# A change to a kernel

A Trainium2 kernel in Tile for eight cores. Each change is traced through the code before it is run; then its result is given, and at the end why.

## The inputs

From the reference program:

~~~python
D_MODEL = 1024
BATCH = 1
SEQ = 256
DEPTH = 2
N_HEADS = 16
HEAD_DIM = D_MODEL // N_HEADS
N_MIXERS = 2
DILATED_GROUPS = ((128, 1), (512, 4), (2048, 16))
N_DIL_GROUPS = len(DILATED_GROUPS)
N_KV_HEADS = 4
Q_PER_KV = N_HEADS // N_KV_HEADS
Q_BLOCK = 128
GRID_W = 64
ROPE_THETA = 10000.0
D_FF = (7 * D_MODEL) // 2
N_EXPERTS = 8
TOP_K = 2
N_MOD = 6
EPS = 1e-6
NEG_INF = -1e30
kernel_name = 'hybrid_dilated_axial_moe_encoder'
_drawn_inputs = setup_float32
def setup_float32(seed: int = 0) -> dict:
    key = jax.random.key(0)
    ks = jax.random.split(key, 18)
    f32 = jnp.float32
    D = D_MODEL
    def nrm(k, shape, fan_in):
        return jax.random.normal(k, shape, f32) * (fan_in ** -0.5)
    return {
        'x': jax.random.normal(ks[0], (BATCH, SEQ, D), f32),
        'c': jax.random.normal(ks[1], (BATCH, D), f32),
        'mod_w': nrm(ks[2], (DEPTH, D, N_MOD * D), D),
        'mod_b': 0.02 * jax.random.normal(ks[3], (DEPTH, N_MOD * D), f32),
        'norm_g': 1.0 + 0.02 * jax.random.normal(ks[4], (DEPTH, 4, D), f32),
        'l0_w_in': nrm(ks[5], (D, N_DIL_GROUPS * 3 * D), D),
        'l0_w_out': nrm(ks[6], (D, D), D),
        'l0_ffn_w_gate': nrm(ks[7], (D, D_FF), D),
        'l0_ffn_w_up': nrm(ks[8], (D, D_FF), D),
        'l0_ffn_w_down': nrm(ks[9], (D_FF, D), D_FF),
        'l1_w_in': nrm(ks[10], (D, D + 2 * N_KV_HEADS * HEAD_DIM), D),
        'l1_q_norm_g': 1.0 + 0.02 * jax.random.normal(ks[11], (HEAD_DIM,), f32),
        'l1_k_norm_g': 1.0 + 0.02 * jax.random.normal(ks[12], (HEAD_DIM,), f32),
        'l1_w_out': nrm(ks[13], (D, D), D),
        'l1_router_w': nrm(ks[14], (D, N_EXPERTS), D),
        'l1_exp_w_gate': nrm(ks[15], (N_EXPERTS, D, D_FF), D),
        'l1_exp_w_up': nrm(ks[16], (N_EXPERTS, D, D_FF), D),
        'l1_exp_w_down': nrm(ks[17], (N_EXPERTS, D_FF, D), D_FF),
    }
def setup_float32(seed=0):
    import zlib
    import numpy as np
    out = dict(_drawn_inputs(seed))
    spreads = {}
    factors = {'l1_q_norm_g': 3.654, 'l1_k_norm_g': 3.653}
    for name, (base, spread) in spreads.items():
        noise = np.random.default_rng([zlib.crc32(name.encode()), seed]).standard_normal(out[name].shape)
        drawn = base * np.exp(spread * noise) if base else spread * noise
        out[name] = __import__('jax').numpy.asarray(drawn.astype(out[name].dtype))
    for name, factor in factors.items():
        out[name] = (out[name] * factor).astype(out[name].dtype)
    return out
def setup_inputs():
    return {k: jnp.asarray(v).astype(jnp.bfloat16) for k, v in setup_float32(0).items()}
~~~

## The kernel

This version passes the check below. Parts that the changes do not touch are left out, as marked.

~~~python
import numpy as np
import concourse.bass as bass
from concourse import mybir
F32, F16, BF = mybir.dt.float32, mybir.dt.float16, mybir.dt.bfloat16
AF = mybir.ActivationFunctionType
ALU = mybir.AluOpType
AX = mybir.AxisListType
RG = [list(range(8))]
D, T, DFF, FS = 1024, 256, 3584, 448
EPS = 1e-6
PERM = np.array([2 * (p % 128) + p // 128 for p in range(256)])
def input_shard_spec():
# ... lines 13 to 21 left out
def _tables():
    import ml_dtypes
    bf = ml_dtypes.bfloat16
    ident = np.eye(128, dtype=np.float16)
    dist = np.zeros((2, 128, 512), np.float32)
    for qt in range(2):
        q = PERM[qt * 128:(qt + 1) * 128][:, None]
        for lo, k, win, dil in (
            (0, PERM, 64, 1),
            (256, PERM[qt * 128:(qt + 1) * 128], 256, 4),
            (384, PERM[qt * 128:(qt + 1) * 128], 1024, 16),
        ):
            d = np.abs(q - k[None, :])
            ok = (d <= win) & (d % dil == 0)
            dist[qt, :, lo:lo + len(k)] = np.where(ok, d, 1e30)
    slopes = np.exp2(-8.0 * np.arange(1, 17) / 16).astype(np.float32)
    nsl = np.zeros((8, 128, 2), np.float32)
    sel = np.zeros((8, 128, 2, 32), np.float32)
    for r in range(8):
        nsl[r, :, 0], nsl[r, :, 1] = slopes[2 * r], slopes[2 * r + 1]
        for t in range(32):
            p = 32 * r + t
            sel[r, p % 128, p // 128, t] = 1.0
    half = 16
    freqs = (10000.0 ** (-np.arange(half, dtype=np.float64) / half))
    cs = np.zeros((128, 2, 256), np.float32)
    rot = np.zeros((128, 128), np.float16)
    for p in range(128):
        d = p % 64
        pos = (PERM // 64) if d < 32 else (PERM % 64)
        ang = pos * freqs[d % 16]
        cs[p, 0], cs[p, 1] = np.cos(ang), np.sin(ang)
        if (d % 32) < 16:
# ... lines 55 to 65 stand in the diff
    order_dep = mybir.DependencyInfo(mybir.DependencyClass.NoSync, mybir.DependencyReason.DATA)
    table = {"load": None, "last": None}
    def act(**kw):
        i = nc.scalar.activation(**kw)
        if table["load"] is not None:
            tc.add_manual_dep(i.ins, table["load"].ins.name, order_dep, reason="table")
        table["last"] = i
        return i
    def use_table(name):
        i = nc.scalar.preload_act_table_set(name)
        if table["last"] is not None:
            tc.add_manual_dep(i.ins, table["last"].ins.name, order_dep, reason="table")
        table["load"] = i
    wq = []
    def wdma(out, in_):
        i = nc.sync.dma_start(out=out, in_=in_)
        if len(wq) >= 2:
            tc.add_manual_dep(i.ins, wq[-2].ins.name, sync_dep, reason="pace")
        wq.append(i)
# ... lines 85 to 92 stand in the diff
        def pa(shape, dt=F32):
            return psa.tile(shape, dt, name="pa", tag="pa")
        def pb(shape, dt=F32):
            return psb.tile(shape, dt, name="pb", tag="pb")
        def exchange(out, in_, pattern, gather):
            with tc.collective(replica_groups=RG, shared_outs=[out], sems=1) as cc:
                (recv,) = cc.sems
                kw = {"repeat": pattern} if gather else {"rearrange": pattern}
                inc = cc.remote_dma_broadcast_einops(out, in_, remote_sem=recv, **kw)
                cc.wait_inc(recv, inc, acquire=[out])
        use_table("natural_log_exp_and_others")
        rowsA = cst.tile([128, 128], BF, name="rowsA")
        rowsB = cst.tile([128, 128], BF, name="rowsB")
        ident = cst.tile([128, 128], F16, name="ident_s")
# ... lines 107 to 114 left out
        dist = early[:, 2048:3072].rearrange("p (q n) -> p q n", q=2)
        hT = early[:, 3072:5120].bitcast(F16).rearrange("p (k t) -> p k t", k=8)
        bias = early[:, 5120:9216].bitcast(F32).rearrange("p (h q n) -> p h q n", h=2, q=2)
        nc.scalar.dma_start(out=xb, in_=ins["x"][0].rearrange("(j q) d -> j q d", q=2))
        nc.scalar.dma_start(out=rowsA[0:96, :], in_=ins["mod_b"].rearrange("l (b p) -> (l b) p", p=128))
        nc.scalar.dma_start(out=rowsB[0:64, :], in_=ins["norm_g"].rearrange("l n (k p) -> (l n k) p", p=128))
        for j, nm in enumerate(("l1_q_norm_g", "l1_k_norm_g")):
            for hh in range(2):
                nc.gpsimd.dma_start(out=rowsB[64 + j:65 + j, 64 * hh:64 * hh + 64],
                                    in_=ins[nm].rearrange("(o d) -> o d", o=1))
        win = wts.tile([128, 9, 8, 128], BF, name="win", tag="w")
        wv = ins["l0_w_in"].rearrange("(k p) n -> p k n", p=128)
        for j in (0, 1, 3, 4, 6, 7, 2, 5, 8):
            wdma(win[:, j], wv[:, :, bass.ds(pid * 128 + j * 1024, 128)])
        nc.gpsimd.dma_start(out=dist, in_=dist_d.rearrange("q p n -> p q n"))
        nsl = cst.tile([128, 2], F32, name="nsl_s")
        sel = cst.tile([128, 2, 32], BF, name="sel_s")
        nc.sync.dma_start(out=nsl[:], in_=nsl_d[bass.ds(pid, 1)].rearrange("o p n -> (o p) n"))
        nc.sync.dma_start(out=sel[:], in_=sel_d[bass.ds(pid, 1)].rearrange("o p q n -> (o p) q n"))
        cs = cst.tile([128, 2, 256], F16, name="cs_s")
# ... lines 135 to 140 stand in the diff
        nc.vector.memset(blk1[:], 0.0)
        nc.vector.memset(blk1[0:64, 0:64], 1.0)
# ... lines 143 to 148 stand in the diff
        cT = cst.tile([128, 8], F32, name="cT")
        nc.vector.tensor_copy(cT[:], p[:, 96:104])
        p = pa([128, 104])
        nc.tensor.matmul(p[:, 0:96], lhsT=rowsA[0:96, :], rhs=ident[0:96, 0:96], start=True, stop=True)
        nc.vector.tensor_copy(vA[:, 0:96], p[:, 0:96])
        vB = cst.tile([128, 66], F32, name="vB")
        p = pa([128, 66])
        nc.tensor.matmul(p[:], lhsT=rowsB[0:66, :], rhs=ident[0:66, 0:66], start=True, stop=True)
        nc.vector.tensor_copy(vB[:], p[:])
        ng = lambda l, n: vB[:, (l * 4 + n) * 8:(l * 4 + n) * 8 + 8]
        cact = cst.tile([128, 8], F16, name="cact")
        ex = wrk.tile([128, 8], F32, name="ex")
        act(out=ex[:], in_=cT[:], func=AF.Exp, scale=-1.0)
        nc.vector.tensor_scalar(out=ex[:], in0=ex[:], scalar1=1.0, scalar2=None, op0=ALU.add)
        nc.vector.reciprocal(out=ex[:], in_=ex[:])
        nc.vector.tensor_tensor(out=cact[:], in0=ex[:], in1=cT[:], op=ALU.mult)
        def modmm(w, nb, name):
            ps = pa([128, nb])
# ... lines 167 to 176 left out
        def addmb(src, nb, off, name):
            out = cst.tile([128, nb], F32, name=name)
            nc.vector.tensor_tensor(out=out[:], in0=src[:].rearrange("p r b -> p (r b)"), in1=vA[:, off:off + nb],
                                    op=ALU.add)
            return out
        def scale1(sc, g, name):
            out = cst.tile([128, 8], F32, name=name)
            nc.vector.scalar_tensor_tensor(out=out[:], in0=sc, scalar=1.0, in1=g, op0=ALU.add, op1=ALU.mult)
            return out
        def prod(a, b, name):
            out = cst.tile([128, 8], F32, name=name)
            nc.vector.tensor_tensor(out=out[:], in0=a, in1=b, op=ALU.mult)
            return out
        mv = addmb(m1, 16, 0, "mv1")
        A1 = scale1(mv[:, 8:16], ng(0, 0), "A1")
        B1 = mv[:, 0:8]
# ... lines 193 to 199 stand in the diff
            act(out=ssq[:], in_=ssq[:], func=AF.Exp, scale=-0.5)
            nc.vector.tensor_scalar(out=diag[:, q], in0=ident[:], scalar1=ssq[:], scalar2=None, op0=ALU.mult)
        for kk in range(4):
            ps = pb([128, 2, 256])
            for j in range(2):
                for q in range(2):
                    nc.tensor.matmul(ps[:, j, q * 128:(q + 1) * 128],
                                     lhsT=xb[:, q, (2 * kk + j) * 128:(2 * kk + j + 1) * 128],
                                     rhs=diag[:, q], start=True, stop=True)
            for j in range(2):
                k = 2 * kk + j
                if j:
                    act(out=hT[:, k], in_=ps[:, j], func=AF.Identity, scale=A1[:, k:k + 1],
                                         bias=B1[:, k:k + 1])
# ... lines 214 to 216 left out
        ps = pb([128, 8, 32])
# ... lines 218 to 227 left out
        for g in range(3):
            for j in range(2):
                ps = pa([128, 256])
# ... lines 231 to 234 left out
                else:
                    nc.vector.tensor_copy(qk[:, 1, g], ps[:])
        vt = cst.tile([128, 2, 3, 128], F16, name="vt")
        for q in range(2):
            ps = pa([128, 3, 128])
            for k in range(8):
                nc.tensor.matmul(ps[:], lhsT=hT[:, k, q * 128:(q + 1) * 128], rhs=win[:, 2::3, k, :],
                                 start=(k == 0), stop=(k == 7))
            (nc.vector.tensor_copy if q else nc.scalar.copy)(vt[:, q], ps[:])
        modw1 = wts.tile([128, 8, 512], BF, name="modw1", tag="w")
        mwv = ins["mod_w"].rearrange("l (k p) n -> l p k n", p=128)
        for j in range(2):
            wdma(modw1[:, 4 * j:4 * j + 4], mwv[0, :, 4 * j:4 * j + 4, bass.ds(pid * 512 + 2048, 512)])
        wo0 = wts.tile([128, 8, 1024], BF, name="wo0", tag="w")
# ... lines 249 to 265 stand in the diff
            nc.vector.reciprocal(out=den[:], in_=den[:])
            nc.vector.tensor_scalar(out=P, in0=P, scalar1=den[:], scalar2=None, op0=ALU.mult)
        def pv(P, O, h, q, vs):
            n = len(vs)
            tp = pb([128, n, 128], F16)
            for i in range(n):
                nc.tensor.transpose(tp[:, i], P[:, i * 128:(i + 1) * 128], ident[:])
            pt = wrk.tile([128, 4, 128], F16, name="pt")
            (nc.scalar.copy if h else nc.vector.tensor_copy)(pt[:, 0:n], tp[:])
            for i in range(n):
                nc.tensor.matmul(O[64 * h:64 * h + 64, q * 128:(q + 1) * 128], lhsT=vs[i], rhs=pt[:, i],
                                 start=(i == 0), stop=(i == n - 1), skip_group_check=True)
        O = pb([128, 256])
        for q in range(2):
            for h in range(2):
                hs = slice(64 * h, 64 * h + 64)
                qs = slice(q * 128, q * 128 + 128)
                S = pa([128, 512])
                nc.tensor.matmul(S[:, 0:256], lhsT=qk[hs, 0, 0, qs], rhs=qk[hs, 1, 0, :], start=True, stop=True)
# ... lines 285 to 291 stand in the diff
                P = wrk.tile([128, 512], F16, name="P")
                softmax_finish(ms[:], neg[:], 512, P[:])
# ... lines 294 to 300 stand in the diff
        AA = [[None] * 2, [None] * 2]
        BB = [[None] * 2, [None] * 2]
        GG[0][0] = prod(mv[:, 0:8], ng(0, 1), "GG00")
        BB[0][1] = mv[:, 8:16]
        AA[0][1] = scale1(mv[:, 16:24], ng(0, 2), "AA01")
        GG[0][1] = prod(mv[:, 24:32], ng(0, 3), "GG01")
        def bck(v):
            return v.unsqueeze(2).broadcast_to([128, 8, 32])
        def bct(v):
            return v.unsqueeze(1).broadcast_to([128, 8, 32])
        def rstd(src):
            sq = wrk.tile([128, 8, 32], BF, name="sq")
            act(out=sq[:], in_=src, func=AF.Square)
            ss = pb([128, 32])
            for m in range(8):
                nc.tensor.matmul(ss[:], lhsT=onesb[:], rhs=sq[:, m], start=(m == 0), stop=(m == 7))
            rs = wrk.tile([128, 32], F32, name="rs")
            act(out=rs[:], in_=ss[:], func=AF.Ln, scale=1.0 / D, bias=epst[:])
# ... lines 319 to 339 stand in the diff
            y = pb([128, 8, 32])
            for m in range(8):
                for k in range(8):
                    nc.tensor.matmul(y[:, m], lhsT=wo[:, k, m * 128:(m + 1) * 128], rhs=OT[:, k],
                                     start=(k == 0), stop=(k == 7))
            return y
        y = outproj(oT, wo0, "OT0")
# ... lines 347 to 403 stand in the diff
            ps = pb([128, 2, 256])
            for j in range(2):
# ... lines 406 to 415 stand in the diff
        AA[1][0] = scale1(mv[:, 8:16], ng(1, 0), "AA10")
        GG[1][0] = prod(mv[:, 16:24], ng(1, 1), "GG10")
        BB[1][1] = mv[:, 24:32]
        AA[1][1] = scale1(mv[:, 32:40], ng(1, 2), "AA11")
# ... lines 420 to 428 stand in the diff
            pn = 128 if j == 0 else 64
            ps = pa([128, 256])
            for k in range(8):
                nc.tensor.matmul(ps[:].rearrange("p (r t) -> p r t", r=8),
                                 lhsT=l1w[:, k, 128 * j:128 * j + 128], rhs=H[:, :, k, :],
                                 start=(k == 0), stop=(k == 7))
            if j:
                nc.scalar.copy(vT[64:128], ps[64:128])
            sq = wrk.tile([128, 256], BF, name="sq1")
            act(out=sq[0:pn], in_=ps[0:pn], func=AF.Square)
            qg = wrk.tile([128, 256], F16, name="qg")
            nc.vector.tensor_scalar(out=qg[0:pn], in0=ps[0:pn], scalar1=vB[0:pn, 64 + j:65 + j], scalar2=None,
                                    op0=ALU.mult)
            ss = pb([128, 256])
            nc.tensor.matmul(ss[0:pn], lhsT=blk1[0:pn, 0:pn], rhs=sq[0:pn], start=True, stop=True)
            rs = wrk.tile([128, 256], F32, name="rs1")
            act(out=rs[0:pn], in_=ss[0:pn], func=AF.Ln, scale=1.0 / 64, bias=epst[0:pn])
# ... lines 446 to 454 stand in the diff
        k2 = cst.tile([128, 256], F16, name="k2")
        nc.vector.tensor_copy(k2[0:64], qkr[0:64, 1])
        nc.scalar.copy(k2[64:128], qkr[0:64, 1])
        v1 = cst.tile([128, 2, 64], F16, name="v1")
        ps = pa([128, 2, 64], F16)
        for q in range(2):
            nc.tensor.transpose(ps[:, q], vT[64:128, q * 128:(q + 1) * 128], ident[64:128, 64:128])
        nc.vector.tensor_copy(v1[:], ps[:])
        O = pb([128, 256])
        for q in range(2):
            for h in range(2):
                hs = slice(64 * h, 64 * h + 64)
                S = pa([128, 256])
                nc.tensor.matmul(S[:], lhsT=qkr[hs, 0, q * 128:(q + 1) * 128], rhs=k2[hs, :], start=True, stop=True)
                neg = wrk.tile([128, 1], F32, name="neg")
                nc.vector.tensor_reduce(out=neg[:], in_=S[:], axis=AX.X, op=ALU.max, negate=True)
                nc.vector.tensor_scalar(out=neg[:], in0=neg[:], scalar1=0.125, scalar2=None, op0=ALU.mult)
                P = wrk.tile([128, 512], F16, name="P")
                den = wrk.tile([128, 1], F32, name="den")
                act(out=P[:, 0:256], in_=S[:], func=AF.Exp, scale=0.125, bias=neg[:], accum_out=den[:])
                nc.vector.reciprocal(out=den[:], in_=den[:])
                nc.vector.tensor_scalar(out=P[:, 0:256], in0=P[:, 0:256], scalar1=den[:], scalar2=None, op0=ALU.mult)
                pv(P, O, h, q, [v1[:, 0], v1[:, 1]])
        oT = cst.tile([128, 256], F16, name="oT1")
# ... lines 479 to 541 stand in the diff
                nc.tensor.matmul(ps[:, i * 128:(i + 1) * 128], lhsT=xo[:, 4 * j + i], rhs=ident[:], start=True, stop=True)
            (nc.scalar.copy if j else nc.vector.tensor_copy)(rows[:, j * 512:(j + 1) * 512], ps[:])
        allx = wts.tile([32, 8, 1024], BF, name="allx", tag="w")
        exchange(allx[:], rows[:], "R p f -> S p R f", True)
        ov = outs[0][0].rearrange("(r t q) d -> q t r d", q=2, t=32)
        for q in range(2):
            (nc.scalar if q else nc.sync).dma_start(out=ov[q], in_=allx[:, 4 * q:4 * q + 4, :])
~~~

## The check

Each version is built for the chip and then run in the instruction-level simulator with its race detector on. The run must end, and the outputs must be finite and agree with the reference within bounds. A version can fail by a data race, a semaphore race, a deadlock, NaN or inf, wrong values, a read of memory that it has not written, or a refusal by the build. The simulator fills memory that was never written with NaN and refuses most reads of bytes that still belong to an earlier tile. Tile gives a tile its slot at its first write; tiles of one tag take their slots in the order in which the code first writes them, while other ready work may be reordered; a deadlock over slots is found when the kernel is built. The race detector takes semaphore waits and drains, with what follows from them, as order. Queue order serves between TensorE's matmuls and transposes, except in the row-tile case below; on another engine it does not order a compute instruction's write after an earlier compute instruction's read, whatever the distance. It also counts as data races, when nothing orders them, two engines on one PSUM bank and 32-partition quadrant, reads included; two matmuls from different row tiles of one tiling mode into one bank and quadrant; and two Pool instructions in which different Q7 cores both read or both write the same 16 partitions, the cores being counted from each operand's start partition. A wait on an engine's compute instruction covers its earlier compute instructions. Most reads of SBUF or PSUM bytes last written under another tensor's name are refused, padding included.

## Change 1, to the kernel above

~~~diff
--- before.py
+++ after.py
@@ -55,11 +55,14 @@
             rot[p + 16, p] = -1.0
         else:
             rot[p - 16, p] = 1.0
-    return ident, dist.astype(bf), nsl, sel.astype(bf), cs.astype(np.float16), rot
+    tri = np.zeros((128, 640), np.float16)
+    tri[:, 0:128] = np.triu(np.ones((128, 128)))
+    tri[:, 128:640] = np.arange(1, 513)[None, :]
+    return ident, dist.astype(bf), nsl, sel.astype(bf), cs.astype(np.float16), rot, tri
 def kernel(tc, ins, outs):
     nc = tc.nc
-    ident_d, dist_d, nsl_d, sel_d, cs_d, rot_d = [
-        nc.inline_tensor(a, name=n) for a, n in zip(_tables(), ("ident", "dist", "nsl", "sel", "cs", "rot"))
+    ident_d, dist_d, nsl_d, sel_d, cs_d, rot_d, tri_d = [
+        nc.inline_tensor(a, name=n) for a, n in zip(_tables(), ("ident", "dist", "nsl", "sel", "cs", "rot", "tri"))
     ]
     pid = nc.sync.partition_id()
     sync_dep = mybir.DependencyInfo(mybir.DependencyClass.Sync, mybir.DependencyReason.DATA)
@@ -85,8 +88,9 @@
         return i
     with (
         tc.sbuf_pool(name="cst", bufs=1) as cst,
-        tc.sbuf_pool(name="wts", bufs=6) as wts,
+        tc.sbuf_pool(name="wts", bufs=7) as wts,
         tc.sbuf_pool(name="wrk", bufs=2) as wrk,
+        tc.sbuf_pool(name="wrk3", bufs=3) as wrk3,
         tc.psum_pool(name="psa", bufs=4) as psa,
         tc.psum_pool(name="psb", bufs=4) as psb,
     ):
@@ -135,6 +139,13 @@
         rot = cst.tile([128, 128], F16, name="rot_s")
         nc.gpsimd.dma_start(out=cs[:], in_=cs_d[:, :, :])
         nc.gpsimd.dma_start(out=rot[:], in_=rot_d[:, :])
+        tri = cst.tile([128, 640], F16, name="tri_s")
+        nc.gpsimd.dma_start(out=tri[:], in_=tri_d[:, :])
+        iota = tri[:, 128:640]
+        rw = cst.tile([128, 8, 8], BF, name="rw")
+        nc.gpsimd.dma_start(out=rw[:], in_=ins["l1_router_w"].rearrange("(k p) e -> p k e", p=128))
+        rem = cst.tile([128, 4, 1024], BF, name="rem")
+        big = cst.tile([128, 6144], BF, name="big")
         onesb = cst.tile([128, 128], BF, name="onesb")
         nc.vector.memset(onesb[:], 1.0)
         blk1 = cst.tile([128, 128], BF, name="blk1")
@@ -143,6 +154,10 @@
         nc.vector.memset(blk1[64:128, 64:128], 1.0)
         epst = cst.tile([128, 1], F32, name="epst")
         nc.vector.memset(epst[:], EPS)
+        ones16 = cst.tile([128, 128], F16, name="ones16")
+        nc.vector.memset(ones16[:], 1.0)
+        identb = cst.tile([128, 128], BF, name="identb")
+        nc.vector.tensor_copy(identb[:], ident[:])
         vA = cst.tile([128, 104], F32, name="vA")
         p = pa([128, 104])
         nc.tensor.matmul(p[:, 96:104], lhsT=rowsA[96:104, :], rhs=ident[96:104, 96:104], start=True, stop=True)
@@ -193,7 +208,7 @@
         xT = cst.tile([128, 8, 32], F32, name="xT")
         diag = cst.tile([128, 2, 128], F16, name="diag")
         for q in range(2):
-            junk = wrk.tile([128, 1024], BF, name="junk")
+            junk = wrk.tile([128, 1024], BF, name="junk", tag="ms")
             ssq = wrk.tile([128, 1], F32, name="ssq")
             act(out=junk[:], in_=xb[:, q], func=AF.Square, accum_out=ssq[:])
             act(out=ssq[:], in_=ssq[:], func=AF.Ln, scale=1.0 / D, bias=epst[:])
@@ -249,17 +264,18 @@
         for j in range(4):
             wdma(wo0[:, 2 * j:2 * j + 2],
                  ins["l0_w_out"].rearrange("(k p) n -> p k n", p=128)[:, 2 * j:2 * j + 2])
-        def load_ffn(g, u, d, name):
-            t = wts.tile([128, 11264], BF, name=name, tag="w")
-            gu = t[:, 0:7168].rearrange("p (k j f) -> p k j f", k=8, j=2)
-            dn = t[:, 7168:11264].rearrange("p (c n) -> p c n", c=4)
+        def load_ffn(g, u, d, name, slot, half):
+            t = wts.tile([128, 10240], BF, name=name, tag="w")
+            gu = t[:, 0:7168].rearrange("p (k f) -> p k f", k=8)
+            dn = t[:, 7168:10240].rearrange("p (c n) -> p c n", c=3)
             for hf in range(2):
                 for j, src in enumerate((g, u)):
-                    wdma(gu[:, 4 * hf:4 * hf + 4, j], src.rearrange("(k p) f -> p k f", p=128)[:, 4 * hf:4 * hf + 4])
-            wdma(dn[:, 0:2], d[0:256].rearrange("(c p) n -> p c n", p=128))
-            wdma(dn[:, 2], d[256:384])
-            wdma(dn[0:64, 3], d[384:448])
-            return gu, dn
+                    wdma(gu[:, 4 * hf:4 * hf + 4, 448 * j:448 * j + 448],
+                         src.rearrange("(k p) f -> p k f", p=128)[:, 4 * hf:4 * hf + 4])
+            wdma(dn, d[0:384].rearrange("(c p) n -> p c n", p=128))
+            r = rem[64 * half:64 * half + 64, slot]
+            wdma(r, d[384:448])
+            return gu, dn, r
         def softmax_finish(src, neg, n, P):
             den = wrk.tile([128, 1], F32, name="den")
             act(out=P, in_=src, func=AF.Exp, scale=-1.0, bias=neg, accum_out=den[:])
@@ -285,7 +301,7 @@
                 for g in (1, 2):
                     nc.tensor.matmul(S[:, 128 + 128 * g:256 + 128 * g], lhsT=qk[hs, 0, g, qs], rhs=qk[hs, 1, g, qs],
                                      start=True, stop=True)
-                ms = wrk.tile([128, 512], F32, name="ms")
+                ms = wrk.tile([128, 512], F32, name="ms", tag="ms")
                 neg = wrk.tile([128, 1], F32, name="neg")
                 nc.vector.tensor_tensor_reduce(out=ms[:], in0=S[:], in1=bias[:, h, q], scale=-1.0, scalar=3.0e38,
                                                op0=ALU.add, op1=ALU.min, accum_out=neg[:])
@@ -294,7 +310,7 @@
                 pv(P, O, h, q, [vt[:, 0, 0, hs], vt[:, 1, 0, hs], vt[:, q, 1, hs], vt[:, q, 2, hs]])
         oT = cst.tile([128, 256], F16, name="oT0")
         nc.vector.tensor_copy(oT[:], O[:])
-        gu0, dn0 = load_ffn(ins["l0_ffn_w_gate"], ins["l0_ffn_w_up"], ins["l0_ffn_w_down"], "ffn0")
+        gu0, dn0, rem0 = load_ffn(ins["l0_ffn_w_gate"], ins["l0_ffn_w_up"], ins["l0_ffn_w_down"], "ffn0", 3, 0)
         m2 = modmm(modw1, 4, "m2")
         mv = addmb(m2, 32, 16, "mv2")
         GG = [[None] * 2, [None] * 2]
@@ -319,21 +335,24 @@
             act(out=rs[:], in_=rs[:], func=AF.Exp, scale=-0.5)
             return rs
         def residual(yps, gg):
-            t = wrk.tile([128, 8, 32], F32, name="rt")
+            t = wrk.tile([128, 8, 32], F32, name="rt", tag="rt")
             nc.vector.tensor_tensor(out=t[:], in0=yps, in1=bck(gg), op=ALU.mult)
             rs = rstd(yps)
             nc.vector.tensor_tensor(out=t[:], in0=t[:], in1=bct(rs[:]), op=ALU.mult)
             nc.vector.tensor_tensor(out=xT[:], in0=xT[:], in1=t[:], op=ALU.add)
-        def modulate_gather(a, b, name):
-            u = wrk.tile([128, 8, 32], F32, name="u")
+        def modulated(a, b, name):
+            u = wrk.tile([128, 8, 32], F32, name="u", tag="u")
             nc.vector.tensor_tensor(out=u[:], in0=xT[:], in1=bck(a), op=ALU.mult)
             rs = rstd(xT[:])
             nc.vector.tensor_tensor(out=u[:], in0=u[:], in1=bct(rs[:]), op=ALU.mult)
             h = cst.tile([128, 8, 32], F16, name=name + "l")
             nc.vector.tensor_tensor(out=h[:], in0=u[:], in1=bck(b), op=ALU.add)
-            H = cst.tile([128, 8, 8, 32], F16, name=name, tag="H")
-            exchange(H[:], h[:], "R p k t -> S p R k t", True)
-            return H
+            return h
+        Hv = big[:, 0:2048].bitcast(F16).rearrange("p (r k t) -> p r k t", r=8, k=8)
+        def modulate_gather(a, b, name):
+            h = modulated(a, b, name)
+            exchange(Hv, h[:], "R p k t -> S p R k t", True)
+            return Hv
         def outproj(oT, wo, name):
             OT = cst.tile([128, 8, 32], F16, name=name)
             exchange(OT[:], oT[:].rearrange("p (s t) -> p s t", s=8), "R p S t -> S p R t", False)
@@ -347,57 +366,63 @@
         residual(y[:], GG[0][0][:])
         H = modulate_gather(AA[0][1][:], BB[0][1], "H0")
         use_table("silu_and_others")
-        l1w = wts.tile([128, 8, 256], BF, name="l1w", tag="w")
+        mid = wts.tile([128, 8192], BF, name="mid", tag="w")
+        l1w = mid[:, 0:2048].rearrange("p (k n) -> p k n", k=8)
+        modw2 = mid[:, 2048:8192].rearrange("p (k n) -> p k n", k=8)
         l1v = ins["l1_w_in"].rearrange("(k p) n -> p k n", p=128)
         wdma(l1w[:, :, 0:128], l1v[:, :, bass.ds(pid * 128, 128)])
         pid2 = nc.sync.snap(pid // 2)
         wdma(l1w[:, :, 128:192], l1v[:, :, bass.ds(pid2 * 64 + 1024, 64)])
         wdma(l1w[:, :, 192:256], l1v[:, :, bass.ds(pid2 * 64 + 1280, 64)])
-        modw2 = wts.tile([128, 8, 768], BF, name="modw2", tag="w")
         for j in range(4):
             wdma(modw2[:, 2 * j:2 * j + 2], mwv[1, :, 2 * j:2 * j + 2, bass.ds(pid * 768, 768)])
         wo1 = wts.tile([128, 8, 1024], BF, name="wo1", tag="w")
         for j in range(4):
             wdma(wo1[:, 2 * j:2 * j + 2],
                  ins["l1_w_out"].rearrange("(k p) n -> p k n", p=128)[:, 2 * j:2 * j + 2])
-        def gate_up(H, gu, at, gb=None):
-            for f in range(4):
-                if f < 3:
-                    ps = pa([128, 2, 256])
-                    for j in range(2):
-                        for k in range(8):
-                            nc.tensor.matmul(ps[:, j].rearrange("p (r t) -> p r t", r=8),
-                                             lhsT=gu[:, k, j, f * 128:(f + 1) * 128], rhs=H[:, :, k, :],
-                                             start=(k == 0), stop=(k == 7))
-                    g_, u_, pn = ps[:, 0], ps[:, 1], 128
-                else:
-                    ps = pa([128, 256])
-                    for k in range(8):
-                        for j in range(2):
-                            nc.tensor.matmul(ps[64 * j:64 * j + 64].rearrange("p (r t) -> p r t", r=8),
-                                             lhsT=gu[:, k, j, 384:448], rhs=H[:, :, k, :],
-                                             start=(k == 0), stop=(k == 7), skip_group_check=True)
-                    g_, u_, pn = ps[0:64], ps[64:128], 64
-                s = wrk.tile([128, 256], F16, name="s")
-                act(out=s[0:pn], in_=g_, func=AF.Silu)
-                nc.vector.tensor_tensor(out=at[0:pn, f], in0=s[0:pn], in1=u_, op=ALU.mult)
-                if gb is not None:
-                    nc.gpsimd.tensor_tensor(out=at[0:pn, f], in0=at[0:pn, f], in1=gb[0:pn], op=ALU.mult)
-        def reduce_scatter(yps, name):
-            yb = cst.tile([128, 8, 8, 32], F16, name=name + "b", tag="yb")
+        def gate_up(gu, rhs, at, half, s, bank, pe=None, ac=None):
+            pe = pe or (lambda a: a.rearrange("p (r t) -> p r t", r=8))
+            ac = ac or (lambda a: a)
+            ch = []
+            for c in range(7):
+                if c % 2 == 0:
+                    ps = bank(c // 2)
+                ch.append(ps[:, c % 2])
+                o = pe(ch[c])
+                for k in range(8):
+                    r = rhs(k)
+                    nc.tensor.matmul(o, lhsT=gu[:, k, c * 128:(c + 1) * 128], rhs=r, start=(k == 0), stop=(k == 7))
+                if c < 4:
+                    pn = 128 if c < 3 else 64
+                    act(out=ac(s[0:pn, c]), in_=ac(ch[c][0:pn]), func=AF.Silu)
+            for f0 in range(0, 448, 64):
+                c, lo = f0 // 128, f0 % 128
+                u, ul = 3 + (f0 + 64) // 128, (f0 + 64) % 128
+                ol = 64 * half if c == 3 else lo
+                nc.vector.tensor_tensor(out=at[ol:ol + 64, c], in0=s[lo:lo + 64, c], in1=ch[u][ul:ul + 64],
+                                        op=ALU.mult)
+        def reduce_scatter(yps, halves=False):
+            yb = big[:, 2048:4096].bitcast(F16).rearrange("p (s m t) -> p s m t", s=8, m=8)
             for i in range(4):
                 for j in range(2):
-                    (nc.scalar.copy if j else nc.vector.tensor_copy)(
-                        yb[:, :, 2 * i + j, :], yps[i][:, j].rearrange("p (s t) -> p s t", s=8))
-            yr = cst.tile([128, 8, 256], F16, name=name + "r", tag="yr")
-            exchange(yr[:], yb[:].rearrange("p s m t -> p s (m t)"), "R p S f -> S p R f", False)
+                    src, dst = yps[i][:, j], yb[:, :, 2 * i + j, :]
+                    if halves:
+                        src = src.rearrange("p (h s t) -> p s h t", h=2, s=8)
+                        dst = dst.rearrange("p s (h t) -> p s h t", h=2)
+                    else:
+                        src = src.rearrange("p (s t) -> p s t", s=8)
+                    (nc.scalar.copy if j else nc.vector.tensor_copy)(dst, src)
+            yr = big[:, 4096:6144].bitcast(F16).rearrange("p (r f) -> p r f", r=8)
+            exchange(yr, yb.rearrange("p s m t -> p s (m t)"), "R p S f -> S p R f", False)
             y = pa([128, 8, 32])
             for r in range(8):
                 nc.tensor.matmul(y[:].rearrange("p m t -> p (m t)"), lhsT=ident[:], rhs=yr[:, r],
                                  start=(r == 0), stop=(r == 7))
             return y
-        at = wrk.tile([128, 4, 256], F16, name="at")
-        gate_up(H, gu0, at)
+        sv = [cst.tile([128, 4, 256], BF, name=f"sv{i}") for i in range(2)]
+        nc.gpsimd.memset(sv[1][:], 0.0)
+        at = wrk.tile([128, 4, 256], BF, name="at", tag="ms")
+        gate_up(gu0, lambda k: H[:, :, k, :], at, 0, sv[0], lambda i: pa([128, 2, 256]))
         use_table("natural_log_exp_and_others")
         yps = []
         for i in range(4):
@@ -406,10 +431,11 @@
                 m = 2 * i + j
                 for f in range(4):
                     pn = 128 if f < 3 else 64
-                    nc.tensor.matmul(ps[:, j], lhsT=dn0[0:pn, f, m * 128:(m + 1) * 128], rhs=at[0:pn, f],
+                    w = dn0[:, f] if f < 3 else rem0
+                    nc.tensor.matmul(ps[:, j], lhsT=w[:, m * 128:(m + 1) * 128], rhs=at[0:pn, f],
                                      start=(f == 0), stop=(f == 3))
             yps.append(ps)
-        y = reduce_scatter(yps, "y0")
+        y = reduce_scatter(yps)
         m3 = modmm(modw2, 6, "m3")
         mv = addmb(m3, 48, 48, "mv3")
         BB[1][0] = mv[:, 0:8]
@@ -420,9 +446,20 @@
         GG[1][1] = prod(mv[:, 40:48], ng(1, 3), "GG11")
         residual(y[:], GG[0][1][:])
         H = modulate_gather(AA[1][0][:], BB[1][0], "H1")
-        experts = []
-        for e in range(3):
-            experts.append(load_ffn(ins["l1_exp_w_gate"][e], ins["l1_exp_w_up"][e], ins["l1_exp_w_down"][e], f"e{e}"))
+        def load_expert(e):
+            return load_ffn(ins["l1_exp_w_gate"][e], ins["l1_exp_w_up"][e], ins["l1_exp_w_down"][e], f"e{e}", e // 2, e % 2)
+        experts = [load_expert(e) for e in range(4)]
+        mw = wts.tile([128, 10240], BF, name="moe", tag="w")
+        htok = mw[:, 0:2048].rearrange("p (h f) -> p h f", h=2)
+        he = [mw[:, 2048 + 2048 * i:4096 + 2048 * i].rearrange("p (k n) -> p k n", k=8) for i in range(2)]
+        av = [mw[:, 6144 + 1024 * i:7168 + 1024 * i].rearrange("p (c n) -> p c n", c=4) for i in range(2)]
+        ohg = mw[:, 8192:9216].bitcast(F16).rearrange("p (h s) -> p h s", h=2)
+        gt = mw[:, 9216:10240].rearrange("p (j t) -> p j t", j=4)
+        ysl = mw[:, 0:4096].rearrange("p (j f) -> p j f", j=4)
+        for i in range(2):
+            nc.gpsimd.memset(av[i][64 - 64 * i:128 - 64 * i, 3], 0.0)
+        for e in range(4, 6):
+            experts.append(load_expert(e))
         qkr = cst.tile([128, 2, 256], F16, name="qkr")
         vT = cst.tile([128, 256], F16, name="vT")
         for j in range(2):
@@ -446,9 +483,9 @@
             act(out=rs[0:pn], in_=rs[0:pn], func=AF.Exp, scale=-0.5)
             rq = pb([128, 256])
             nc.tensor.matmul(rq[0:pn], lhsT=rot[0:pn, 0:pn], rhs=qg[0:pn], start=True, stop=True)
-            t1 = wrk.tile([128, 256], F32, name="t1")
+            t1 = wrk.tile([128, 256], F32, name="t1", tag="rt")
             nc.vector.tensor_tensor(out=t1[0:pn], in0=qg[0:pn], in1=cs[0:pn, 0], op=ALU.mult)
-            t2 = wrk.tile([128, 256], F32, name="t2")
+            t2 = wrk.tile([128, 256], F32, name="t2", tag="u")
             nc.vector.tensor_tensor(out=t2[0:pn], in0=rq[0:pn], in1=cs[0:pn, 1], op=ALU.mult)
             nc.vector.tensor_tensor(out=t1[0:pn], in0=t1[0:pn], in1=t2[0:pn], op=ALU.add)
             nc.vector.tensor_tensor(out=qkr[0:pn, j], in0=t1[0:pn], in1=rs[0:pn], op=ALU.mult)
@@ -479,63 +516,189 @@
         nc.vector.tensor_copy(oT[:], O[:])
         y = outproj(oT, wo1, "OT1")
         residual(y[:], GG[1][0][:])
-        H = modulate_gather(AA[1][1][:], BB[1][1], "H2")
-        rw = cst.tile([128, 8, 8], BF, name="rw")
-        nc.gpsimd.dma_start(out=rw[:], in_=ins["l1_router_w"].rearrange("(k p) e -> p k e", p=128))
-        gat = cst.tile([128, 2, 8], F16, name="gat")
-        id32 = cst.tile([8, 8], F32, name="id32")
-        nc.vector.tensor_copy(id32[:], ident[0:8, 0:8])
-        lt = pa([8, 256])
+        h2 = modulated(AA[1][1][:], BB[1][1], "H2")
+        tr = pa([32, 1024], F16)
         for k in range(8):
-            nc.tensor.matmul(lt[:].rearrange("p (r t) -> p r t", r=8), lhsT=rw[:, k], rhs=H[:, :, k, :],
-                             start=(k == 0), stop=(k == 7))
-        lts = cst.tile([8, 256], F32, name="lts")
-        nc.vector.tensor_copy(lts[:], lt[:])
-        for q in range(2):
-            lg = pa([128, 8])
-            nc.tensor.matmul(lg[:], lhsT=lts[:, q * 128:(q + 1) * 128], rhs=id32[:], start=True, stop=True)
-            top = wrk.tile([128, 8], F32, name="top")
-            nc.vector.max(out=top[:], in_=lg[:])
-            msk = wrk.tile([128, 8], F32, name="msk")
-            nc.vector.tensor_scalar(out=msk[:], in0=lg[:], scalar1=top[:, 1:2], scalar2=None, op0=ALU.is_ge)
-            neg = wrk.tile([128, 1], F32, name="neg")
-            nc.vector.tensor_scalar(out=neg[:], in0=top[:, 0:1], scalar1=-1.0, scalar2=None, op0=ALU.mult)
-            el = wrk.tile([128, 8], F32, name="el")
-            act(out=el[:], in_=lg[:], func=AF.Exp, bias=neg[:])
-            den = wrk.tile([128, 1], F32, name="den")
-            nc.vector.tensor_tensor(out=el[:], in0=el[:], in1=msk[:], op=ALU.mult)
-            nc.vector.tensor_reduce(out=den[:], in_=el[:], axis=AX.X, op=ALU.add)
-            nc.vector.reciprocal(out=den[:], in_=den[:])
-            nc.vector.tensor_scalar(out=gat[:, q], in0=el[:], scalar1=den[:], scalar2=None, op0=ALU.mult)
-        ones16 = cst.tile([128, 128], F16, name="ones16")
-        nc.vector.memset(ones16[:], 1.0)
+            nc.tensor.transpose(tr[:, k * 128:(k + 1) * 128], h2[:, k], ident[:])
+        lg = pb([32, 8])
+        for k in range(8):
+            nc.tensor.matmul(lg[:], lhsT=h2[:, k], rhs=rw[:, k], start=(k == 0), stop=(k == 7))
+        own = cst.tile([32, 1024], BF, name="own", tag="rows")
+        nc.scalar.copy(own[:, 0:512], tr[:, 0:512])
+        nc.vector.tensor_copy(own[:, 512:1024], tr[:, 512:1024])
+        pay = cst.tile([32, 32], F16, name="pay")
+        top = wrk.tile([32, 8], F32, name="top")
+        nc.vector.max(out=top[:], in_=lg[:])
+        idx = wrk.tile([32, 8], mybir.dt.uint32, name="idx")
+        nc.vector.max_index(out=idx[:], in_max=top[:], in_values=lg[:])
+        neg = wrk.tile([32, 1], F32, name="neg2")
+        nc.vector.tensor_scalar(out=neg[:], in0=top[:, 0:1], scalar1=-1.0, scalar2=None, op0=ALU.mult)
+        el = wrk.tile([32, 8], F32, name="el")
+        act(out=el[:], in_=lg[:], func=AF.Exp, bias=neg[:])
+        idf = wrk.tile([32, 2], F32, name="idf")
+        nc.vector.tensor_scalar(out=idf[:], in0=idx[:, 0:2], scalar1=1.0, scalar2=None, op0=ALU.add)
+        i8 = iota[0:32, 0:8]
+        m1_ = wrk.tile([32, 8], F32, name="m1_")
+        nc.vector.tensor_scalar(out=m1_[:], in0=i8, scalar1=idf[:, 0:1], scalar2=None, op0=ALU.is_equal)
+        nc.vector.scalar_tensor_tensor(out=pay[:, 0:8], in0=i8, scalar=idf[:, 1:2], in1=m1_[:], op0=ALU.is_equal,
+                                       op1=ALU.add)
+        nc.vector.memset(pay[:, 8:9], 0.0)
+        nc.vector.tensor_tensor_scan(out=pay[:, 9:17], data0=iota[0:32, 0:1].broadcast_to([32, 8]), data1=pay[:, 0:8],
+                                     initial=0.0, op0=ALU.mult, op1=ALU.add)
+        den = wrk.tile([32, 1], F32, name="den2")
+        nc.vector.tensor_tensor_reduce(out=el[:], in0=el[:], in1=pay[:, 0:8], scale=1.0, scalar=0.0, op0=ALU.mult,
+                                       op1=ALU.add, accum_out=den[:])
+        nc.vector.reciprocal(out=den[:], in_=den[:])
+        nc.vector.tensor_scalar(out=pay[:, 16:24], in0=el[:], scalar1=den[:], scalar2=None, op0=ALU.mult)
+        route = cst.tile([128, 2, 24], F16, name="route")
+        with tc.collective(replica_groups=RG, shared_outs=[htok, route[:]], sems=2) as cc:
+            s0, s1 = cc.sems
+            pat, sz = "R (h p) f -> S (R p) h f", {"h": 2, "p": 16}
+            n0 = cc.remote_dma_broadcast_einops(htok, own[:], remote_sem=s0, repeat=pat, sizes=sz)
+            n1 = cc.remote_dma_broadcast_einops(route[:], pay[:, 0:24], remote_sem=s1, repeat=pat, sizes=sz)
+            cc.wait_inc(s1, n1, acquire=[route[:]])
+            cc.wait_inc(s0, n0, acquire=[htok])
         use_table("silu_and_others")
-        yps = [pb([128, 2, 256]) for _ in range(4)]
+        msk = route[:, :, 0:8]
+        rp = pa([128, 4, 8])
+        rank, cnt, off = rp[:, 0:2], rp[:, 2], rp[:, 3]
+        nc.tensor.matmul(rp[:, 2:4].rearrange("p a e -> p (a e)"), lhsT=ones16[:], rhs=route[:, 0, 0:16], start=True,
+                         stop=False)
+        nc.tensor.matmul(rp[:, 2:4].rearrange("p a e -> p (a e)"), lhsT=ones16[:], rhs=route[:, 1, 0:16], start=False,
+                         stop=True)
+        nc.tensor.matmul(rank[:, 0], lhsT=tri[:, 0:128], rhs=route[:, 0, 0:8], start=True, stop=True)
+        nc.tensor.matmul(rank[:, 1], lhsT=ones16[:], rhs=route[:, 0, 0:8], start=True, stop=False)
+        nc.tensor.matmul(rank[:, 1], lhsT=tri[:, 0:128], rhs=route[:, 1, 0:8], start=False, stop=True)
+        ints = cst.tile([1, 16], mybir.dt.int32, name="ints")
+        nc.vector.tensor_scalar(out=ints[:], in0=rp[0:1, 2:4].rearrange("p a e -> p (a e)"), scalar1=0.0,
+                                scalar2=None, op0=ALU.max)
+        nc.vector.tensor_scalar(out=ints[:, 0:8], in0=rp[0:1, 2], scalar1=1.0, scalar2=None, op0=ALU.max)
+        rm = cst.tile([128, 2, 8], F32, name="rm")
+        nc.vector.tensor_tensor(out=rm[:], in0=rank, in1=msk, op=ALU.mult)
+        def onehot(e):
+            oh = wrk3.tile([128, 2, 256], BF, name="oh")
+            for h in range(2):
+                (nc.vector if e < 2 else nc.gpsimd).tensor_scalar(
+                    out=oh[:, h], in0=iota[:, 0:256], scalar1=rm[:, h, e:e + 1], scalar2=None, op0=ALU.is_equal)
+            return oh
+        ohs = {0: onehot(0)}
+        ET = mybir.EngineType
+        reg = {}
+        for et, eng, lo in ((ET.PE, nc.tensor, 0), (ET.DVE, nc.vector, 0), (ET.Activation, nc.scalar, 0)):
+            _, v = nc.values_load_multi_w_load_instructions(
+                ints[0:1, 0:8], engines={et}, min_val=1, max_val=256, skip_runtime_bounds_check_because="counts of 256 tokens")
+            one, two = [], []
+            for e in range(8):
+                a = eng.shape_register(2 * e)
+                b = eng.shape_register(2 * e + 1)
+                eng.move_shape([a, b], [[(1, v[e])], [(1, v[e]), (256, 2)]])
+                one.append(a)
+                two.append(b)
+            offs = None
+            if et != ET.PE:
+                _, offs = nc.values_load_multi_w_load_instructions(
+                    ints[0:1, 8:16], engines={et}, min_val=0, max_val=512, skip_runtime_bounds_check_because="sums of counts")
+            reg[et] = (one, two, offs)
+        gate = route[:, :, 16:24]
+        pos = wrk.tile([128, 2, 8], F32, name="pos")
+        ofb = cst.tile([128, 8], F32, name="ofb")
+        nc.vector.tensor_copy(ofb[:], off)
+        nc.vector.tensor_tensor(out=pos[:], in0=rm[:], in1=ofb[:].unsqueeze(1).broadcast_to([128, 2, 8]), op=ALU.add)
+        nc.vector.tensor_tensor(out=pos[:], in0=pos[:], in1=msk, op=ALU.mult)
+        sab = cst.tile([128, 2, 2], F32, name="sab")
+        gab = cst.tile([128, 2, 2], F32, name="gab")
+        nc.vector.tensor_reduce(out=sab[:, 0], in_=pos[:], axis=AX.X, op=ALU.max)
+        nc.vector.tensor_reduce(out=sab[:, 1], in_=pos[:], axis=AX.X, op=ALU.add)
+        nc.vector.tensor_tensor(out=sab[:, 1], in0=sab[:, 1], in1=sab[:, 0], op=ALU.subtract)
+        sel8 = wrk.tile([128, 2, 8], F32, name="sel8")
+        nc.vector.tensor_tensor(out=sel8[:], in0=pos[:], in1=sab[:, 0].unsqueeze(2).broadcast_to([128, 2, 8]),
+                                op=ALU.is_equal)
+        nc.vector.tensor_tensor(out=sel8[:], in0=sel8[:], in1=gate, op=ALU.mult)
+        nc.vector.tensor_reduce(out=gab[:, 0], in_=sel8[:], axis=AX.X, op=ALU.add)
+        nc.vector.tensor_reduce(out=gab[:, 1], in_=gate, axis=AX.X, op=ALU.add)
+        nc.vector.tensor_tensor(out=gab[:, 1], in0=gab[:, 1], in1=gab[:, 0], op=ALU.subtract)
+        def by(et, two=False):
+            def f(e):
+                return lambda a: a.shape_from_register(reg[et][1 if two else 0][e])
+            return f
+        PEn, ACn, VEn = by(ET.PE), by(ET.Activation), by(ET.DVE)
+        AC2, VE2 = by(ET.Activation, True), by(ET.DVE, True)
+        yp = [pb([128, 2, 256]) for _ in range(4)]
+        gp = [pa([128, 2, 256]) for _ in range(4)]
+        for i in range(4):
+            nc.vector.memset(yp[i][:], 0.0)
+            nc.vector.memset(gp[i][:], 0.0)
+        Yt = big[:].rearrange("p (m n) -> p m n", m=8)
+        def gather(e):
+            h = he[e % 2]
+            for i in range(4):
+                ps = gp[i]
+                for j in range(2):
+                    for q in range(2):
+                        nc.tensor.matmul(PEn(e)(ps[:, j]), lhsT=htok[:, q, (2 * i + j) * 128:(2 * i + j + 1) * 128],
+                                         rhs=PEn(e)(ohs[e][:, q]), start=(q == 0), stop=(q == 1))
+                o = h[:, 2 * i:2 * i + 2]
+                if i % 2:
+                    act(out=AC2(e)(o), in_=AC2(e)(ps[:]), func=AF.Copy)
+                else:
+                    nc.vector.tensor_copy(VE2(e)(o), VE2(e)(ps[:]))
+        gather(0)
         for e in range(8):
-            if e >= 3:
-                experts.append(load_ffn(ins["l1_exp_w_gate"][e], ins["l1_exp_w_up"][e], ins["l1_exp_w_down"][e], f"e{e}"))
-            gu, dn = experts[e]
-            gp = pa([128, 256])
-            dg = wrk.tile([128, 2, 128], F16, name="dg")
-            for q in range(2):
-                nc.vector.tensor_scalar(out=dg[:, q], in0=ident[:], scalar1=gat[:, q, e:e + 1], scalar2=None, op0=ALU.mult)
-                nc.tensor.matmul(gp[:, q * 128:(q + 1) * 128], lhsT=ones16[:], rhs=dg[:, q], start=True, stop=True)
-            gb = wrk.tile([128, 256], F16, name="gb")
-            nc.scalar.copy(gb[:], gp[:])
-            at = wrk.tile([128, 4, 256], F16, name="at")
-            gate_up(H, gu, at, gb)
+            if e >= 6:
+                experts.append(load_expert(e))
+            if e < 7:
+                ohs[e + 1] = onehot(e + 1)
+            gu, dn, rm_e = experts[e]
+            half = e % 2
+            at = av[half]
+            gate_up(gu, lambda k: PEn(e)(he[e % 2][:, k]), at, half, sv[half], lambda i: gp[i][:], PEn(e), ACn(e))
+            if e < 7:
+                gather(e + 1)
+            if e == 2:
+                for h in range(2):
+                    nc.gpsimd.tensor_scalar(out=ohg[:, h], in0=iota, scalar1=sab[:, 0, h:h + 1],
+                                            scalar2=gab[:, 0, h:h + 1], op0=ALU.is_equal, op1=ALU.mult)
+                    t = wrk.tile([128, 512], F16, name="P")
+                    nc.gpsimd.tensor_scalar(out=t[:], in0=iota, scalar1=sab[:, 1, h:h + 1],
+                                            scalar2=gab[:, 1, h:h + 1], op0=ALU.is_equal, op1=ALU.mult)
+                    nc.gpsimd.tensor_tensor(out=ohg[:, h], in0=ohg[:, h], in1=t[:], op=ALU.add)
+            if e == 5:
+                for j in range(4):
+                    for h in range(2):
+                        nc.tensor.matmul(gp[3][:, 1, h * 128:(h + 1) * 128], lhsT=ohg[:, h, j * 128:(j + 1) * 128],
+                                         rhs=ident[:], start=True, stop=True)
+                    nc.vector.tensor_copy(gt[:, j], gp[3][:, 1])
+            for i in range(4):
+                for j in range(2):
+                    m = 2 * i + j
+                    for f in range(4):
+                        w = dn[:, f] if f < 3 else rem[:, e // 2]
+                        nc.tensor.matmul(PEn(e)(yp[i][:, j]), lhsT=w[:, m * 128:(m + 1) * 128], rhs=PEn(e)(at[:, f]),
+                                         start=(f == 0), stop=(f == 3))
+                et = ET.Activation if i % 2 else ET.DVE
+                o = Yt[:, 2 * i:2 * i + 2, bass.ds(reg[et][2][e], 256)]
+                (nc.scalar.copy if i % 2 else nc.vector.tensor_copy)(o, yp[i][:])
+        use_table("natural_log_exp_and_others")
+        for j in range(4):
+            ps = pa([128, 1024], BF)
             for m in range(8):
-                for f in range(4):
-                    pn = 128 if f < 3 else 64
-                    nc.tensor.matmul(yps[m // 2][:, m % 2], lhsT=dn[0:pn, f, m * 128:(m + 1) * 128], rhs=at[0:pn, f],
-                                     start=(e == 0 and f == 0 and m % 2 == 0), stop=(e == 7 and f == 3),
-                                     skip_group_check=True)
-        use_table("natural_log_exp_and_others")
-        y = reduce_scatter(yps, "y1")
+                nc.tensor.transpose(ps[:, m * 128:(m + 1) * 128], Yt[:, m, j * 128:(j + 1) * 128], identb[:])
+            nc.vector.tensor_copy(ysl[:, j, 0:512], ps[:, 0:512])
+            nc.scalar.copy(ysl[:, j, 512:1024], ps[:, 512:1024])
+        yps = []
+        for i in range(4):
+            ps = pb([128, 2, 256])
+            for j in range(2):
+                m = 2 * i + j
+                for t in range(4):
+                    nc.tensor.matmul(ps[:, j], lhsT=ysl[:, t, m * 128:(m + 1) * 128], rhs=gt[:, t], start=(t == 0),
+                                     stop=(t == 3))
+            yps.append(ps)
+        y = reduce_scatter(yps, True)
         residual(y[:], GG[1][1][:])
         xo = cst.tile([128, 8, 32], BF, name="xo")
         nc.vector.tensor_copy(xo[:], xT[:])
-        rows = cst.tile([32, 1024], BF, name="rows")
+        rows = cst.tile([32, 1024], BF, name="rows", tag="rows")
         for j in range(2):
             ps = pa([32, 512])
             for i in range(4):
~~~

### Trace

1. Hunks in order.
- Tables: `tri` [128,640] F16, holding an upper triangle and 1..512.
- Pools: `wts` goes to 7 slots; `wrk3` is added.
- Constants: `tri`, `rw`, `rem` [128,4,1024], `big` [128,6144], `ones16`, `identb`.
- Tags: `junk`/`ms`/`at` share "ms"; `rt`/`t1` and `u`/`t2` share.
- `load_ffn`: 10240-element tiles; the last 64 down rows go to one half of a `rem` slot.
- `modulated` is split out; `Hv`, `yb`, `yr` and later `Yt` are views of `big`.
- `mid` joins `l1w` and `modw2`.
- `gate_up`: seven chunks of 128 columns. `reduce_scatter` gains `halves`.
- Layer-0 down projection uses `rem0`. Experts 0 to 5 are loaded early, with the `moe` tile between 3 and 4.
- The MoE becomes routed: `pay`/`route`, counts in registers, one-hot gathers, `Yt`, final scatter.

2. `gate_up` columns. Gate is 0..447 and up is 448..895. At f0=0, `u` = 3+64//128 = 3 and `ul` = 64, so column 448. At f0=64, `u` = 4, `ul` = 0, column 512. At f0=384, c=3, `u` = 3+448//128 = 6, `ul` = 64, column 832 = 448+384. The mapping holds. Input `s` is in SBUF and `ch[u]` in PSUM, so there are not two SBUF inputs in different quadrants.

3. Chunks c=0 and c=1 share a bank. Does the second `start` damage the first? Chunk 0's eight matmuls finish before chunk 1 begins, and the Trainium skill's PSUM page says `first_mm` clears bits, not data. Chunk 0 survives.

4. Routing payload. Columns 0:8 are masks, column 8 is zero, and the scan writes 9:17, an inclusive prefix that reads as an exclusive prefix in 8:16. Column 16 is then overwritten by `pay[:, 16:24]`. Only 0:24 is sent, so the unwritten 24:32 is never read. `ones16` summation gives counts in `rp[:, 2]` and offsets in `rp[:, 3]`.

5. Ranks. `tri[k,m]` is 1 for k<=m, giving inclusive ranks from 1; half 1 adds all of half 0 through `ones16`. Iota also starts at 1, so unselected zero never matches. All values up to 512 are exact in F16.

6. Token order. The payload goes to partition 16R+p, half h; columns of the final product run h*128+16s+t. `"p (h s t) -> p s h t"` with s=8 gives t=16, matching.

7. Weight slots. Sequence: modw0 and early (taken to be on tag "w", their creation being left out), win, modw1, wo0, ffn0, mid, and wo1, which reuses modw0's slot; then e0..e3 reuse those of early, win, modw1 and wo0, `moe` takes ffn0's, e4 mid's, e5 wo1's. Are e4 and e5 a cycle, being written in the code before mid and wo1 are last read? Those readers are matmuls that need no later "w" tile, and ready work may pass the blocked loads. No cycle is visible. e6 and e7 follow e0 and e1.

8. PSUM slots. `yp` holds four `pb` and `gp` four `pa` through the loop. No `pa` or `pb` call occurs inside it; `gather` and `gt` write into `gp`. After the loop, `pa` and `pb` wait on releases that the loop has supplied. It closes.

9. Columns beyond a count. `gate_up` multiplies all 256 columns. `gp` and `yp` are cleared by memsets; `sv[0]` was filled by layer 0 and `sv[1]` by `nc.gpsimd.memset(sv[1][:], 0.0)`. Elements c=3 read only `s[0:64]`. Tails are finite, and `PEn(e)(at[:, f])` omits them.

10. `Yt` writes 256 columns at an offset of at most 512, so up to 768 = 6144/8. Ascending experts overwrite the earlier tails, and only 512 columns are read. Bounds hold.

11. The fourth down chunk. `at[ol:ol+64, 3]` fills rows 0:64 for even e and 64:128 for odd e; the other half is zeroed by `av[i][64 - 64 * i:128 - 64 * i, 3]`. The weights are `rem[:, e // 2]`, used as `lhsT=w[:, m * 128:(m + 1) * 128]`, all 128 partitions. Therefore both halves of a slot must have been written before the even expert runs, even though one is multiplied by zero. Who writes each half?

12. First trip, e=0: slot 0 has half 0 from e0 and half 1 from e1, both loaded in `experts = [load_expert(e) for e in range(4)]`. Middle trip, e=4: slot 2 has e4 and e5 from `for e in range(4, 6)`. Both were written before the loop.

13. Trip e=6: `if e >= 6: experts.append(load_expert(e))` loads e6 only, into `rem[0:64, 3]`. Slot 3's other half belongs to e7, whose load is issued at the next trip. Did anything earlier write `rem[64:128, 3]`? `load_ffn(..., "ffn0", 3, 0)` wrote half 0 of slot 3 only. `rem` gets no memset in its hunk, and as a new name it is not touched by unchanged lines. So the e=6 matmul at f=3 reads 64 partitions of `rem` that nothing has written.

14. Can reordering rescue it? The e7 load follows that read in code, so it is a write after read and must wait for it. The zeros in `at` do not help, since NaN times zero is NaN, which would spread through `yp`, `Yt` and the output. Layer 0 escapes because `rem0` covers 64 rows.

15. Space. `wts` is 7*20480 = 143360 bytes, and `big` replaces the old H, yb and yr. Tag sharing pays back about 12 KiB of the additions. The exact total cannot be formed because constant lines are left out; a rough sum is close under the limit, so a refusal remains possible.

16. Weighing. Slot waits, banks and routing arithmetic show no fault in the printed lines. The read of `rem[64:128, 3]` at expert 6 happens on every schedule. The forecast is a read of never-written memory, whose consequence would be NaN; a build refusal for space is the lesser risk.

Verdict before the run: it reads memory that it has not written, or goes out of bounds (chance of passing: 5 in 100).

### Result

The version read memory that it had not written, or went out of bounds.

~~~text
concourse.bass_interp.WorkerFailure: Worker process crashed during simulation: 1 (exit code 1), 2 (exit code 1), 3 (exit code 1), 4 (exit code 1), 5 (exit code 1), 6 (exit code 1), 7 (exit code 1), 8 (exit code 1)
Worker 1 raised RuntimeError: Attempt to read data for sbuf tensor rem_155 (id: 18) accessed memory that's partially uninitialized
(The other workers' errors are in this exception's `raised`, and on stderr.)
~~~

## Trying a fix

Step 13 found it: the partly uninitialized `rem` in the message is `rem[64:128, 3]`, read at f=3 of expert 6. `if e >= 6` loads one expert per trip. Loading e7 beside e6 supplies the missing half; slots 0 to 2 already have both.

~~~diff
--- before.py
+++ after.py
@@ -645,6 +645,6 @@
         gather(0)
         for e in range(8):
-            if e >= 6:
-                experts.append(load_expert(e))
+            if e == 6:
+                experts += [load_expert(6), load_expert(7)]
             if e < 7:
                 ohs[e + 1] = onehot(e + 1)
~~~

Both halves of slot 3 are now written ahead of expert 6's down projection, and the zeroed half of `at` meets finite weights. Experts 2 to 7 and `moe` need seven "w" slots, exactly the pool, and e7 takes one whose readers precede it, so no cycle arises. The remaining risk is a fault the crash hid, such as the Pool memset of `av[0]` starting at partition 64 racing with full-height Pool writes. Chance of passing: 66 in 100.

The patched version passed the check.

The pass confirms that slot 3 now has both halves before expert 6 reads it; it was not run on a chip. The Pool race named in the forecast was not reported. The patch cures the fault and keeps the routing. Expert 6's f=3 matmuls now wait for the last of expert 7's paced loads. Clearing `rem[64:128, 3]` beforehand would be another place, not run.

## Why change 1 failed

The rule comes from the check: bytes never written may not be read by a matmul, even where a zero operand, here `av[0][64:128, 3]`, multiplies them. Before the change each load filled what its reader used, since `dn[0:pn, f, m * 128:(m + 1) * 128]` stopped at row 64 in the fourth chunk. Harm on a chip is unclear: finite leftover bytes times zero add nothing, while NaN or infinity would spoil the output.

The trace in hindsight. Step 13 decided it, with step 11 supplying the full-height read, and both hold. Recounted: slot 6 // 2 = 3, half 0; layer 0's call ends in `"ffn0", 3, 0`; seven slots of 20480 bytes make 143360; the three shared tags of step 1 save 8192 + 2048 + 2048 = 12288 bytes. Step 14's NaN fits the fill but was not seen, because the read was refused first. Steps 7 and 15 rested on left-out lines, and "a rough sum is close under the limit" was given with no sum shown. The result settles both doubts: the version was built and reached simulation. The patched version passed, so no second fault showed behind the first.

To carry over. When a change packs two half-height loads into one slot and reads the slot at full height, check for every pair, the last included, that both halves are written before the first reader, even where a zero operand masks the other half.
